# A change to a kernel

A Trainium2 kernel in raw Bass. Each change is traced through the code before it is run; then its result is given, and at the end why.

## The inputs

From the reference program:

~~~python
D_MODEL = 1024
BATCH = 1
SEQ = 512
DEPTH = 1
DN_HEADS = 4
DN_HEAD_DIM = 128
DN_WIDTH = DN_HEADS * DN_HEAD_DIM
DN_CONV = 5
DN_CHUNK = 64
N_DIR = 2
SWA_Q_HEADS = 8
SWA_KV_HEADS = 2
SWA_HEAD_DIM = 64
SWA_WIDTH = SWA_Q_HEADS * SWA_HEAD_DIM
SWA_KV_WIDTH = SWA_KV_HEADS * SWA_HEAD_DIM
WINDOW = 128
BLOCK = 128
ROPE_THETA = 10000.0
EPS = 1e-6
MIX_WIDTH = DN_WIDTH + SWA_WIDTH
SPLITS = (DN_WIDTH, DN_WIDTH, DN_WIDTH, DN_WIDTH, N_DIR * DN_HEADS, N_DIR * DN_HEADS,
          SWA_WIDTH, SWA_KV_WIDTH, SWA_KV_WIDTH, SWA_WIDTH)
IN_WIDTH = 4 * DN_WIDTH + 2 * N_DIR * DN_HEADS + 2 * SWA_WIDTH + 2 * SWA_KV_WIDTH
MIX_WIDTH_2 = D_MODEL
ATT_WIDTH = MIX_WIDTH_2 // 2
GMLP_WIDTH = MIX_WIDTH_2 - ATT_WIDTH
ATT_HEAD_DIM = 64
N_ATT_HEADS = ATT_WIDTH // ATT_HEAD_DIM
N_GMLP_GROUPS = 8
GMLP_GROUP_DIM = GMLP_WIDTH // N_GMLP_GROUPS
CHUNK = 128
Q_BLOCK = 128
D_FF = 2816
CONV_WIDTH = 3
Q_END = ATT_WIDTH
K_END = 2 * ATT_WIDTH
V_END = 3 * ATT_WIDTH
def setup_inputs(seed=0):
    out = dict(first_inputs(seed))
    for name, value in second_inputs(seed + 1).items():
        if name != "x":
            out[name + "_2"] = value
    return out
def setup_inputs(seed=0):
    import zlib
    import numpy as np
    out = dict(_drawn_inputs(seed))
    spreads = {}
    factors = {'norm_w': 3.627,
     'dn_out_norm_w': 5.81,
     'swa_q_norm_w': 8.0,
     'swa_k_norm_w': 8.0,
     'swa_sinks': 8.0,
     'norm_mix_g_2': 3.922,
     'gmlp_norm_g_2': 31.745,
     'norm_ffn_g_2': 13.064,
     'conv_b_2': 27.709,
     'norm_final_g_2': 21.596,
     'b_spatial_2': 4.2,
     'b_forget_2': 3.957}
    for name, (base, spread) in spreads.items():
        noise = np.random.default_rng([zlib.crc32(name.encode()), seed]).standard_normal(out[name].shape)
        drawn = base * np.exp(spread * noise) if base else spread * noise
        out[name] = __import__('jax').numpy.asarray(drawn.astype(out[name].dtype))
    for name, factor in factors.items():
        out[name] = (out[name] * factor).astype(out[name].dtype)
    return out
~~~

## The kernel

This version passes the check below. Parts that the changes do not touch are left out, as marked.

~~~python
import math
import numpy as np
import concourse.bass as bass
from concourse import mybir
F32 = mybir.dt.float32
F32R = mybir.dt.float32r
BF16 = mybir.dt.bfloat16
ALU = mybir.AluOpType
ACT = mybir.ActivationFunctionType
AX = mybir.AxisListType
KB = 1024
BASE = 16512
# ... lines 13 to 65 left out
def const_tile():
# ... lines 67 to 75 left out
    put("ones", 1.0)
# ... lines 77 to 106 left out
    def then_inc(self, sem, n):
        return self
# ... lines 109 to 112 left out
class Mark:
# ... lines 114 to 116 left out
    def up(self, key):
        self.n += 1
        assert self.value.setdefault(key, self.n) == self.n, (self.sem.name, key)
        return self.sem
    def at(self, key):
        return self.sem, self.value.get(key, 1)
# ... lines 123 to 125 left out
    def wait_ge(self, sem, value):
        if self.seen.get(sem.name, 0) < value:
            self.seen[sem.name] = value
            self.e.wait_ge(sem, value)
class Ring:
    def __init__(self, emptied, held, at):
        self.emptied, self.held, self.at = emptied, held, at
    def over(self, ids):
        self.ids, self.i = list(ids), 0
    def take(self, key, by, hold=False):
# ... lines 136 to 139 left out
        assert key not in self.at, key
        self.at[key] = (b, self.emptied[b])
# ... lines 142 to 146 left out
def program(nc, x, xt, wflat, cfd, ppd, prd, wsd, tbd, seld, out):
    psum = [nc.alloc_psum_tensor(f"bank{i}", [128, 512], F32) for i in range(8)]
    def sb(name, shape, dt, kb):
        return nc.alloc_sbuf_tensor_at(name, shape, dt, offset=BASE + int(round(kb * KB)))
    NS = 4
    RAW = [sb(f"raw{i}", [128, 1024], F32, 4 * i) for i in range(NS)]
    WH = [sb(f"wh{i}", [128, 1024], F32R, 16 + 4 * i) for i in range(NS)]
    WL = [sb(f"wl{i}", [128, 1024], F32R, 32 + 4 * i) for i in range(NS)]
    C0 = 48
    CT = sb("consts", [128, NCF], F32, C0)
    PT_ = sb("pparams", [128, NPP], F32, C0 + 12)
    RT = sb("rparams", [128, NPR], F32, C0 + 13.125)
    GAIN = sb("gain", [128, 1024], F32, C0 + 16.25)
    NUb = sb("nub", [128, 128], BF16, C0 + 20.25)
    IDb = sb("idb", [128, 128], BF16, C0 + 20.75)
    M3 = sb("m3", [128, 384], F32, C0 + 21)
    CE = sb("ceps", [128, 2], F32, C0 + 22.5)
    small_at = [C0 + 22.625]
    def small(name, cols, shape=None):
        t = sb(name, shape or [128, cols], F32, small_at[0])
        small_at[0] += ((cols * 4 + 31) // 32 * 32) / KB
        assert small_at[0] <= C0 + 28
        return t
    Z0 = C0 + 28
    def zb(name, shape, dt, kb):
        n = 1
        for s in shape[1:]:
            n *= s
        assert kb + n * (2 if dt == BF16 else 4) / KB <= 131.8, name
        return sb(name, shape, dt, Z0 + kb)
    def cf(name, i=0):
        a, w = CF[name]
        return CT[:, a + 128 * i:a + 128 * (i + 1)] if name == "LM" else CT[:, a:a + w]
# ... lines 180 to 189 left out
    XT = zb("xt", [128, 8, 512], F32, 48)
    RB = zb("rb", [128, 512], F32, 116)
    XS1 = zb("xs1", [128, 4, 1024], F32, 88)
    QK = zb("qk", [128, 8, 512], F32, 48)
    VC = zb("vc", [128, 4, 512], F32, 64)
# ... lines 195 to 200 stand in the diff
    R1 = zb("r1", [128, 512], F32, 122)
    R2 = zb("r2", [128, 512], F32, 124)
    SQQ = zb("sqq", [128, 4, 512], F32, 72)
    SQK = zb("sqk", [128, 4, 128], F32, 80)
    TURN = {what: zb("turn" + what, [128, 2, 4, 64], F32, at) for what, at in (("q", 118), ("k", 120))}
    QHL = [sb(f"qhl{h}", [128, 512], F32R, 2 * h) for h in range(8)]
# ... lines 207 to 209 left out
    SS = [small(f"ss{i}", 4) for i in range(3)]
# ... lines 211 to 214 left out
    BETA, NBETA, NGC, GG, SPA, SPB, GC, GL, EG, EGL, EL, NBEG = (g4(n) for n in (
# ... lines 216 to 219 left out
    SSK = small("ssk", 8, [128, 4, 2])
# ... lines 221 to 231 left out
    def work(i, *at):
        at = dict(zip(("XZ", "DD", "MR", "DT"), at))
# ... lines 234 to 250 left out
    WORK = [work(0, *four_at(zb, 32)), work(1, *four_at(sb, 16)), work(2, *four_at(sb, 32)),
            work(3, (zb, (112, 124)), two_at(zb, 108), two_at(sb, C0 + 16.25), two_at(zb, 104))]
# ... lines 253 to 257 left out
    SCAN = [dict(VB=zb("vb0", [128, 512], F32, 68), KD=zb("kd0", [128, 512], F32, 36),
                 VN=zb("vn0", [128, 512], F32, 40), S=zb("s0", [128, 512], F32, 112)),
            dict(VB=zb("vb1", [128, 512], F32, 70), KD=zb("kd1", [128, 512], F32, 46),
                 VN=zb("vn1", [128, 512], F32, 66), S=zb("s1", [128, 512], F32, 124))]
    WS = sb("ws", [128, 8, 128], F32, C0 + 3)
    TB = sb("tb", [128, 896], F32, C0 + 7)
    SEL = sb("sel", [96, 8, 128], BF16, C0 + 7)
    C3 = sb("c3", [96, 512], BF16, C0 + 10.5)
# ... lines 266 to 302 left out
    def mark(name):
        marks.append(Mark(nc, name))
        return marks[-1]
    const_set = mark("const_set")
    w_hi, w_lo, dense = mark("w_hi"), mark("w_lo"), mark("dense")
# ... lines 308 to 314 stand in the diff
    proj = mark("proj")
    inv_p, inv_a, inv_v, inv_g = mark("inv_p"), mark("inv_a"), mark("inv_v"), mark("inv_g")
    scan_p, scan_a, scan_v, scan_g = mark("scan_p"), mark("scan_a"), mark("scan_v"), mark("scan_g")
    swa_p, swa_a, swa_v, swa_g = mark("swa_p"), mark("swa_a"), mark("swa_v"), mark("swa_g")
    dn_a, dn_v, dn_g = mark("dn_a"), mark("dn_v"), mark("dn_g")
    resid = mark("resid")
    fg_p, fg_a, fg_v = mark("fg_p"), mark("fg_a"), mark("fg_v")
    fa_p, fa_a, fa_v, fa_g, fa_l = mark("fa_p"), mark("fa_a"), mark("fa_v"), mark("fa_g"), mark("fa_l")
    qk_hi, qk_lo, v_lo = mark("qk_hi"), mark("qk_lo"), mark("v_lo")
    gm_p, gm_a, gm_v, gm_g = mark("gm_p"), mark("gm_a"), mark("gm_v"), mark("gm_g")
    ffn_a, ffn_v, act_hi, act_lo = mark("ffn_a"), mark("ffn_v"), mark("act_hi"), mark("act_lo")
    fin_a, fin_v, fin_g = mark("fin_a"), mark("fin_v"), mark("fin_g")
# ... lines 327 to 350 left out
    G, BI = Ring(emptied, held, BANK), Ring(emptied, held, BANK)
    do = lambda *a: ORDER.append(a)
    issued = [NS, 0]
    last_split = [27]
    def w_ahead(u):
        u = min(u, last_split[0], NU - 1)
        while issued[1] <= u:
# ... lines 358 to 360 left out
            do("prep", issued[1])
# ... lines 362 to 365 left out
    def split(which, tb, half):
        G.take((which, tb, half), (x_lo, (which, tb, half)))
        do("split", which, tb, half)
# ... lines 369 to 384 left out
    G.over(range(8))
    do("begin")
    issued[1] = 1
    for k in range(8):
        if k < 2:
            do("prep_half", k)
        do("x_split", k)
        if k % 2:
            w_ahead(k // 2)
    for tb in range(4):
        do("stat", 0, tb)
        do("scale", 0, tb)
    do("masks")
    for u0, by in ((U_Q, lambda tb: (proj, ("q", tb))), (U_KV, lambda tb: (proj, ("v", tb)))):
        for tb in range(4):
            G.take(("tok", u0, tb), by(tb))
        for i in range(4):
# ... lines 402 to 406 left out
            if u0 == U_KV:
                do("rope_sq", i)
# ... lines 409 to 411 left out
        if u0 == U_Q:
            do("rope_tables")
            G.take("rb", (norm_a, "rb"))
            do("rms_row")
    def qk_norm():
        for j in range(8):
            G.take(("qsum", j), (qk_a, ("ln", j)))
            do("qsum", j)
            yield
        for j in range(8):
            do("qexp", j)
# ... lines 423 to 429 left out
    def gates():
# ... lines 431 to 433 left out
        do("gate2")
        yield
    def rope_turn(ids):
        for i in ids:
            G.take(("rope", i), (rope_v, ("lo", i, 1)))
            do("rope_t", i)
            yield
    def invert(cb):
# ... lines 442 to 449 left out
        do("inv_m", cb)
# ... lines 451 to 456 left out
        do("inv_mt", cb)
# ... lines 458 to 463 left out
        for lvl in range(1, 7):
            take(("x", lvl), (inv_v, ("x", cb, lvl)))
            do("inv_x", cb, lvl)
            if lvl == 2:
                do("inv_tri", cb)
            if lvl == 4:
                do("inv_causal", cb)
# ... lines 471 to 473 left out
            do("inv_d", cb, lvl)
# ... lines 475 to 477 left out
        do("inv_x7", cb)
# ... lines 479 to 483 left out
    def swa():
        pieces = 32
        for n in range(pieces + 2):
# ... lines 487 to 497 left out
            if 0 <= n - 2 < pieces:
                do("swa_o", n - 2)
# ... lines 500 to 503 left out
    for j in range(12):
# ... lines 505 to 509 left out
        if j < 9:
            do("conv_rms", j)
            do("conv_copy", j)
        if j:
            do("conv", j - 1)
            do("silu", j - 1)
        if j == 0:
            do("gate_dt")
        if j == 2:
            do("gate_beta")
        if j >= 9:
            do("conv_rms", j)
# ... lines 522 to 526 left out
        if 2 <= j <= 9:
            do("square", j - 2)
        if j in (1, 4):
            step(g2)
    do("conv", 11)
    do("silu", 11)
    G.over((0, 1, 2, 3))
    g1 = in_turn(qk_norm(), *(g for i in range(4) for g in (rope_turn((i,)), to_tokens("v", (i,)))), rope_turn((4,)), to_tokens("k"))
    PREP = {(0, 2): U_SZ + 2, (1, 1): U_SZ + 3, (1, 3): U_Z, (2, 2): U_Z + 1, (3, 0): U_Z + 2, (4, 0): U_Z + 3}
    def tok_pieces(u0, name):
        ids, i = G.ids, G.i
        G.over((0, 1, 2, 3))
        for tb in range(4):
            G.take(("tok", u0, tb), (proj, (name, tb)))
        G.ids, G.i = ids, i
        for n in range(16):
            k, tb = n // 4, n % 4
            do("tok_b", u0, k, "n0", SLOT0, 512, tb)
            if (u0 - U_SZ + k, tb) in PREP:
                w_ahead(PREP[u0 - U_SZ + k, tb])
            if k == 3 and u0 == U_SZ:
                do("tok_end", u0, tb)
# ... lines 549 to 556 stand in the diff
    BI.over((4,))
    gi = [invert(cb) for cb in range(4)]
    gs = swa()
    decays = [(cb, d) for cb in EARLY + LATE for d in range(2)]
    for n in tok_pieces(U_Z, "z"):
# ... lines 562 to 567 left out
        if 7 <= n < 15:
            do("inv_mb", *decays[n - 7])
        if n in (12, 14):
            step(gi[EARLY[n // 2 - 6]])
        if n == 13:
            BANK[("swa", 5)] = (5, emptied[5])
            G.over((6, 7))
            step(gs)
    assert not step(g1)
    for b in (4, 6, 7):
        BANK[("swa", b)] = (b, emptied[b])
    BI.over((0, 1, 2, 3))
# ... lines 580 to 593 left out
    for g in gi:
        assert not step(g)
# ... lines 596 to 600 left out
    BI.over(range(8))
    G = BI
    def take_at(b, key, by):
        BI.over((b,))
# ... lines 605 to 656 left out
    do("z_gain")
# ... lines 658 to 664 left out
    BI.over((2, 4))
    split("m1", 0, 1)
    split("m1", 1, 1)
    scan_qs(1, 3)
    scan_vn(1, 3)
    BI.over((0, 2))
    split("m1", 2, 1)
    split("m1", 3, 1)
# ... lines 673 to 679 left out
    BI.over((2, 4, 0, 1))
# ... lines 681 to 910 left out
    for tb in range(4):
        do("down_last", tb)
        do("finish", tb)
    do("end")
    def x_at(X, which, tb, half):
        slot = slot_of[which]
        a, d_ = slot[half * 4], slot[half * 4 + 2]
        ts = slice(tb * 128, (tb + 1) * 128)
        if slot[half * 4 + 3] == a + 3:
            return X[:, a:a + 4, ts]
        return X[:].rearrange("p (a b) n -> p a b n", b=2)[:, a // 2:d_ // 2 + 1:(d_ - a) // 2, :, ts]
# ... lines 922 to 934 left out
    def sync_engine(e):
        on = On(e)
# ... lines 937 to 949 left out
        def begin():
# ... lines 951 to 972 left out
        def b2_load():
# ... lines 974 to 977 left out
            on.wait_ge(*rope_v.at("ko"))
# ... lines 979 to 995 left out
        def finish(tb):
# ... lines 997 to 1001 left out
        return dict(begin=begin, load=load, x_again=x_again, b2_load=b2_load, twice=twice, gain=gain, finish=finish, end=end)
    def pool_engine(e):
        on = On(e)
        def prep(u):
            n = widths[u]
            on.wait_ge(*w_hi.at(u))
            if u == U_F:
                lo = slice(32, 40)
                wh, raw = (t_[:].rearrange("p (k c) -> p k c", c=128)[:, :, lo] for t_ in (WH[u % NS], RAW[u % NS]))
                e.tensor_tensor(wh, raw, wh.bitcast(F32), ALU.subtract).then_inc(w_lo.up(u), 1)
                return
            e.tensor_tensor(WL[u % NS][:, 0:n], RAW[u % NS][:, 0:n], WH[u % NS][:, 0:n].bitcast(F32), ALU.subtract).then_inc(w_lo.up(u), 1)
        def prep_half(k):
            on.wait_ge(*w_hi.at(0 if k else "first"))
# ... lines 1016 to 1021 stand in the diff
            on.wait_ge(*inv_v.at(("mb0", cb, d)))
            e.tensor_tensor(h3(mb), h3(mb), bc4((cf("SL"), cf("SU"))[d]), ALU.mult).then_inc(inv_g.up(("mb1", cb, d)), 1)
            if d:
                on.wait_ge(*inv_g.at(("mb1", cb, 1)))
                both = W["MB"][0][:]
                e.tensor_tensor(both, both, mb, ALU.add).then_inc(inv_g.up(("mb", cb)), 1)
        def inv_first(cb):
            W = WORK[cb]
            on.wait_ge(*inv_g.at(("m", cb)))
            for d in range(2):
                e.tensor_tensor(h3(W["DD"][:, lower(d)]), h3(raw(cb)), bc4(cf("LM", d)), ALU.mult).then_inc(
                    inv_g.up(("dd", cb, 0, d)), 1)
        def inv_d(cb, lvl):
# ... lines 1035 to 1040 left out
        def inv_tri(cb):
# ... lines 1042 to 1045 left out
            for d in (1, 0):
                e.tensor_tensor(h3(MP[cb][:, d, :]), h3(raw(cb)), bc4(cf(("triL", "triU")[d])), ALU.mult).then_inc(
                    inv_g.up(("mp", cb, d)), 1)
        def inv_x7(cb):
            W = WORK[cb]
            on.wait_ge(*const_set.at("half"))
            for d in range(2):
# ... lines 1053 to 1055 left out
                e.tensor_tensor(h3(W["NH"][d][:]), h3(W["DT"][:, upper(d)].bitcast(F32)), bc4(HALF[:]), ALU.subtract).then_inc(
                    inv_g.up(("nh", cb, d)), 1)
        def inv_causal(cb):
            for d in range(2):
                at = h3(AT[cb][:, d, :])
                on.wait_ge(*inv_v.at(("a0", cb, d)))
                e.tensor_tensor(at, at, bc4(cf(("triU", "triL")[d])), ALU.mult).then_inc(inv_g.up(("a", cb, d)), 1)
        def inv_m(cb):
            r = h3(raw(cb))
            on.wait_ge(*inv_v.at(("m0", cb)))
            e.tensor_tensor(r, r, bc4(cf("ident")), ALU.add).then_inc(inv_g.up(("m", cb)), 1)
        def z_gain():
# ... lines 1068 to 1072 left out
        def swa_o(n):
# ... lines 1074 to 1101 left out
        def fa_low(j):
            on.wait_ge(*x_hi.at(("m2", j)))
            e.tensor_tensor(XL[:, j, :], ATT[:, j, :], XH[:, j, :].bitcast(F32), ALU.subtract).then_inc(fa_l.up(j), 1)
        def gm_w():
            on.wait_ge(s_b2, 48)
            for half in range(2):
                w4 = WS[:, 4 * half:4 * half + 4, :]
                e.tensor_tensor(w4, w4, bc4(cf("triU")), ALU.mult).then_inc(gm_g.up(("w", half)), 1)
        def gm_sq(n):
            on.wait_ge(*proj.at(("vg", n)))
            on.wait_ge(*fg_v.at("lo"))
            if n > 1:
                on.wait_ge(*gm_v.at(("ss", n - 2)))
            e.tensor_tensor(VSQ[n % 2][:], VG[:, n, :], VG[:, n, :], ALU.mult).then_inc(gm_g.up(("sq", n)), 1)
        def gm_gain(tb):
            on.wait_ge(*gm_v.at(("ss", 3)))
            on.wait_ge(s_params, 32)
            e.tensor_tensor(VG[:, tb, :], VG[:, tb, :], pr("gmlp_norm_g_2"), ALU.mult).then_inc(gm_g.up(("gain", tb)), 1)
        def finish(tb):
            if tb == 3:
# ... lines 1122 to 1128 stand in the diff
        def act(out_, in_, f, up, **k):
            return e.activation(out_, in_, f, **k).then_inc(up, 1)
        def begin():
            e.dma_start(RAW[0][:, 0:512], unit0[:, 0:512]).then_inc(s_w_first, 16)
            e.dma_start(PT_[:, 0:8], ppd[:, 0:8]).then_inc(s_gain, 16)
            e.dma_start(CT[:, 0:128], cfd[:, 0:128]).then_inc(s_ident, 16)
            on.wait_ge(*const_set.at("eps"))
            act(CE[:, 1:2], eps, ACT.Sqrt, norm_a.up("table"))
        def prep_half(k):
            on.wait_ge(*(s_w[0] if k else s_w_first, 16))
            act(WH[0][:, k * 512:(k + 1) * 512], RAW[0][:, k * 512:(k + 1) * 512], ACT.Copy, w_hi.up(0 if k else "first"))
        def x_split(k):
            on.wait_ge(s_gain, 16)
            on.wait_ge(s_xt[k], 16)
            act(XH[:, k, :], XT[:, k, :], ACT.Copy, x_hi.up(("n0", k)), scale=pp("norm_w", k))
# ... lines 1144 to 1147 left out
        def prep(u):
# ... lines 1149 to 1156 left out
        def stat(i, tb):
# ... lines 1158 to 1162 left out
            act(XS[:, tb, :], H[:, tb, :], ACT.Square, norm_a.up(("ss", i, tb)), accum_out=SS[i][:, tb:tb + 1])
            on.wait_ge(*norm_a.at(("ss", i, tb)))
            act(RS[i][:, tb:tb + 1], SS[i][:, tb:tb + 1], ACT.Sqrt, norm_a.up(("rms", i, tb)), bias=eps, scale=1.0 / D)
        def split(which, tb, half):
# ... lines 1167 to 1175 left out
        def conv_copy(j):
            b, _ = BANK[("ch", U_CH + j)]
            dst = QK[:, j, :] if j < 8 else VC[:, j - 8, :]
            on.wait_ge(*conv_v.at((j, 0)))
            on.wait_ge(s_params, 32)
            act(dst, psum[b][:, :], ACT.Copy, conv_a.up(j), scale=pp("dn_conv_w", j * 5 + 2))
        def silu(j):
            dst = QK[:, j, :] if j < 8 else VC[:, j - 8, :]
            on.wait_ge(*conv_v.at((j, 4)))
            act(dst, dst, ACT.Silu, conv_s.up(j))
# ... lines 1186 to 1192 stand in the diff
            act(SL8[j][:], psum[b][:, :], ACT.Ln, qk_a.up(("ln", j)), bias=eps)
        def qexp(j):
            on.wait_ge(*qk_a.at(("ln", j)))
            on.wait_ge(*const_set.at("lnq"))
            act(SL8[j][:], SL8[j][:], ACT.Exp, qk_a.up(("exp", j)), scale=-0.5, bias=LNQ[:] if j < 4 else 0.0)
        def to_tok(what, cb):
            b, _ = BANK[(what, cb)]
            on.wait_ge(*tok_p.at((what, cb)))
            on.wait_ge(*qk_v.at(7))
            act((VT if what == "v" else KT)[:, cb, :], psum[b][:, :], ACT.Copy, tok_a.up((what, cb)))
        def gate1():
# ... lines 1204 to 1208 left out
            for d in range(2):
                act(BETA[:, d], bl[:, d], ACT.Exp, gate_a.up(("beta", d)), scale=-1.0)
            on.wait_ge(*gate_v.at("abs"))
            act(SPB[:], SPB[:], ACT.Exp, gate_a.up("exp"), scale=-1.0)
            on.wait_ge(*gate_a.at("exp"))
            act(SPB[:], SPB[:], ACT.Ln, gate_a.up("ln"), bias=1.0)
        def gate2():
# ... lines 1216 to 1220 left out
        def rope_sq(tb):
            on.wait_ge(*proj.at(("q", tb)))
            act(SQQ[:, tb, :], SWR[:, tb, 128:640], ACT.Square, rope_a.up(("sq", tb)))
        def rope_root(tb):
            on.wait_ge(*rope_v.at(("ss", tb)))
            act(SSQ[:, tb, :], SSQ[:, tb, :], ACT.Sqrt, rope_a.up(("root", tb)), bias=eps, scale=1.0 / 64)
        def rope_keys():
            on.wait_ge(*proj.at(("k", 3)))
            act(SQK[:], SWR[:, :, 0:128], ACT.Square, rope_a.up("sqk"))
            on.wait_ge(*rope_v.at("ssk"))
            act(SSK[:], SSK[:], ACT.Sqrt, rope_a.up("rootk"), bias=eps, scale=1.0 / 64)
# ... lines 1232 to 1247 left out
        def tok_end(u0, tb):
# ... lines 1249 to 1251 left out
            r = dict(scale=RS[0][:, tb:tb + 1])
# ... lines 1253 to 1273 left out
        def inv_decay(cb, d):
# ... lines 1275 to 1278 left out
            act(ee, ee, ACT.Exp, inv_a.up(("ee", cb, d)), scale=-1.0)
# ... lines 1280 to 1291 left out
        def inv_d(cb, lvl):
# ... lines 1293 to 1297 left out
        def swa_e(n):
# ... lines 1299 to 1301 left out
            act(PM[n % 2][:, 0:nk], PM[n % 2][:, 0:nk], ACT.Exp, swa_a.up(("p", n)), bias=MX[:, qb, h:h + 1], scale=-1.0,
# ... lines 1303 to 1312 left out
        def kd_first(d):
# ... lines 1314 to 1317 left out
            for h in range(4):
                act(hs(SCAN[d]["KD"], h), hs(KT[:, cb, :], h), ACT.Copy, scan_a.up(("kd", d) if h == 3 else ("kd", d, h)),
                    scale=EGL[:, d, cb, h:h + 1])
# ... lines 1321 to 1333 left out
        def scan_oq(d, r):
            if o_first(d, r):
# ... lines 1336 to 1338 left out
                for h in range(4):
                    act(hs(O[:, cb, :], h), hs(psum[b], h), ACT.Copy, scan_a.up(("oq", d, r) if h == 3 else ("oq", d, r, h)),
                        scale=EG[:, d, cb, h:h + 1])
        def dn_sq(cb):
# ... lines 1343 to 1346 left out
            on.wait_ge(*dn_a.at(("sq", cb, 3)))
# ... lines 1348 to 1360 left out
        def gelu(u0, tb):
# ... lines 1362 to 1364 left out
            if u0 == U_U2:
                on.wait_ge(*gm_v.at(("ss", 3)))
            act(X[:, tb, :], psum[b][:, :], ACT.Gelu_apprx_tanh, proj.up((name, tb)))
        def qk2(j, what):
# ... lines 1369 to 1374 left out
            for i, half in ((0, slice(0, 64)), (1, slice(64, 128))):
                act(X[j % 2][half, i, :], psum[b][half, :], ACT.Copy, qk_hi.up((name, j, i)), scale=1.0 if what else 0.125)
# ... lines 1377 to 1401 left out
        def gm_root():
            on.wait_ge(*gm_v.at(("ss", 3)))
            act(VSS[:], VSS[:], ACT.Sqrt, gm_a.up("root"), bias=eps, scale=1.0 / 64)
        def up_post(j):
            for half, T_, c in ((0, TA, j), (1, TGG, 22 + j)):
# ... lines 1407 to 1413 left out
                act(T_[j % 2][:], psum[b][:, :], ACT.Identity, ffn_a.up((j, half)), scale=pp("conv_w_2", 88 + c), bias=pp("conv_b_2", c))
# ... lines 1415 to 1423 left out
        def finish(tb):
            for n in range(2):
                on.wait_ge(*fin_v.at(("h", tb, n)))
                on.wait_ge(*dense.at((U_DOWN - 1, 0)))
                act(OUT[:, tb, n * 512:(n + 1) * 512], H[:, tb, n * 512:(n + 1) * 512], ACT.Square, fin_a.up(("sq", tb, n)),
                    accum_out=SF[:, tb, n:n + 1])
            on.wait_ge(*fin_v.at(("ss", tb)))
            act(SF[:, tb, 2:3], SF[:, tb, 2:3], ACT.Sqrt, fin_a.up(("rms", tb)), bias=eps, scale=1.0 / D)
            if tb == 3:
                on.wait_ge(*fin_g.at("hg"))
                on.wait_ge(*fin_v.at(("r", 3)))
                act(OUT[:, 3, 0:512], HG[:], ACT.Copy, fin_a.up("out"), scale=SF[:, 3, 2:3])
# ... lines 1436 to 1439 left out
        return dict(begin=begin, x_split=x_split, rms_row=rms_row, prep=prep, prep_half=prep_half, stat=stat, split=split, conv_copy=conv_copy, silu=silu, square=square, qsum=qsum, qexp=qexp, to_tok=to_tok,
                    gate1=gate1, gate2=gate2, rope_sq=rope_sq, rope_root=rope_root, rope_keys=rope_keys, rope_t=rope_t, tok=tok, tok_end=tok_end, z_silu=z_silu, inv_decay=inv_decay, inv_mr=inv_mr,
                    inv_x=inv_x, inv_d=inv_d, swa_e=swa_e, swa_t=swa_t, kd_first=kd_first, scan_v=scan_vn, scan_av=scan_av, scan_oq=scan_oq,
                    dn_sq=dn_sq, forget=forget, cum_a=cum_a, gelu=gelu, qk2=qk2, fa_exp=fa_exp, fa_t=fa_t, fa_o=fa_o_, fa_split=fa_split,
                    gm_root=gm_root, up_post=up_post,
                    a_prep=a_prep, finish=finish)
    def vector_engine(e):
        on = On(e)
        def tt(out_, a, b, op, up):
            return e.tensor_tensor(out_, a, b, op).then_inc(up, 1)
        def ts(out_, a, s1, s2, op0, up, *op1):
            return e.tensor_scalar(out_, a, s1, s2, op0, *op1).then_inc(up, 1)
        def stt(out_, a, s, b, op0, op1, up):
            return e.scalar_tensor_tensor(out_, a, s, b, op0, op1).then_inc(up, 1)
        def begin():
            e.memset(CE[:, 0:1], EPS).then_inc(const_set.up("eps"), 1)
            e.memset(ZERO[:], 0.0).then_inc(const_set.up("zero"), 1)
        def x_split(k):
            on.wait_ge(*x_hi.at(("n0", k)))
            stt(XL[:, k, :], XT[:, k, :], pp("norm_w", k), XH[:, k, :].bitcast(F32), ALU.mult, ALU.subtract, x_lo.up(("n0", k)))
        def scale(i, tb):
# ... lines 1461 to 1468 left out
        def split(which, tb, half):
            b, _ = BANK[(which, tb, half)]
            on.wait_ge(*x_hi.at((which, tb, half)))
            tt(x_at(XL, which, tb, half), x_from(b, which), x_at(XH, which, tb, half).bitcast(F32), ALU.subtract,
               x_lo.up((which, tb, half)))
        def masks():
            on.wait_ge(s_const, 16)
            on.wait_ge(s_ident, 16)
            ts(NUb[:], cf("SU"), NEG, None, ALU.mult, const_set.up("nu"))
            ts(M3[:, 0:128], cf("SL"), NEG, None, ALU.mult, const_set.up("m3a"))
            e.memset(M3[:, 128:256], 0.0).then_inc(const_set.up("m3b"), 1)
# ... lines 1480 to 1485 stand in the diff
        def conv_rms(j):
            p = psum[BANK[("ch", U_CH + j)][0]]
            on.wait_ge(*norm_a.at("rb"))
            on.wait_ge(*dense.at((U_CH + j, 0)))
            tt(p[:, :], p[:, :], RB[:], ALU.mult, conv_v.up((j, 0)))
        def conv(j):
            b, _ = BANK[("ch", U_CH + j)]
            dst = QK[:, j, :] if j < 8 else VC[:, j - 8, :]
            on.wait_ge(*conv_a.at(j))
            for n, i in enumerate((0, 1, 3, 4)):
                lo, hi, sh = max(0, 2 - i), min(T, T + 2 - i), i - 2
                if n:
# ... lines 1498 to 1503 stand in the diff
        def gate_dt():
            dch = lambda ap: ap.rearrange("p c (d h) -> p d c h", d=2)
            dl = dch(BD[:, :, 8:16])
            on.wait_ge(*proj.at(("bd", 3)))
            on.wait_ge(s_params, 32)
# ... lines 1509 to 1513 left out
        def gate_beta():
            on.wait_ge(*gate_a.at(("beta", 1)))
            ts(BETA[:], BETA[:], 1.0, None, ALU.add, gate_v.up("b1"))
# ... lines 1517 to 1519 left out
            ts(NBETA[:], BETA[:], -1.0, None, ALU.mult, gate_v.up("nbeta"))
            on.wait_ge(*gate_v.at("abs"))
            ts(SPA[:], SPA[:], 0.0, None, ALU.max, gate_v.up("pos"))
# ... lines 1523 to 1529 left out
        def gate2():
# ... lines 1531 to 1536 left out
            tt(EGL[:], GL[:], GC[:], ALU.subtract, gate_v.up("egl"))
            ts(NGC[:], GC[:], -1.0, None, ALU.mult, gate_v.up("ngc"))
# ... lines 1539 to 1543 left out
        def rope_tables():
            on.wait_ge(s_const, 16)
            on.wait_ge(s_params, 32)
            cs, sn = (cf(n).rearrange("p (t d) -> p t d", d=64) for n in ("cos", "sin"))
            for what in "qk":
                w = pr(f"swa_{what}_norm_w").unsqueeze(1).broadcast_to([128, 4, 64])
                t_ = TURN[what]
                tt(t_[:, 0], cs, w, ALU.mult, rope_v.up((what, "cos")))
                for o, i in HALVES:
                    tt(t_[:, 1, :, o:o + 32], sn[:, :, o:o + 32], w[:, :, i:i + 32], ALU.mult, rope_v.up((what, "sin", o)))
        def rope_sq(tb):
            on.wait_ge(*rope_a.at(("sq", tb)))
            e.tensor_reduce(SSQ[:, tb, :], SQQ[:, tb, :].rearrange("p (h d) -> p h d", d=64), AX.X, ALU.add).then_inc(
                rope_v.up(("ss", tb)), 1)
        def rope_root(tb):
            on.wait_ge(*rope_a.at(("root", tb)))
            e.reciprocal(SSQ[:, tb, :], SSQ[:, tb, :]).then_inc(rope_v.up(("r", tb)), 1)
        def rope(tb):
# ... lines 1562 to 1564 left out
            on.wait_ge(*rope_v.at(("r", tb)))
            tt(x, x, SSQ[:, tb, :].unsqueeze(2).broadcast_to([128, 8, 64]), ALU.mult, rope_v.up(("s", tb)))
            on.wait_ge(*rope_v.at(("s", tb)))
            tt(r1, x, table(0), ALU.mult, rope_v.up(("c", tb)))
            for o, i in HALVES:
                tt(r2[:, :, o:o + 32], x[:, :, i:i + 32], table(1)[:, :, o:o + 32], ALU.mult, rope_v.up(("sn", tb, o)))
            on.wait_ge(*rope_v.at(("sn", tb, 32)))
            tt(x.rearrange("p (i g) d -> p g i d", g=2), r1.rearrange("p (g i) d -> p g i d", g=2),
               r2.rearrange("p (g i) d -> p g i d", g=2), ALU.add, rope_v.up(("qo", tb)))
        def rope_keys():
            on.wait_ge(*rope_a.at("sqk"))
            e.tensor_reduce(SSK[:], SQK[:].rearrange("p t (h d) -> p t h d", d=64), AX.X, ALU.add).then_inc(rope_v.up("ssk"), 1)
        def rope_k():
# ... lines 1578 to 1580 left out
            e.reciprocal(SSK[:], SSK[:]).then_inc(rope_v.up("rk"), 1)
            on.wait_ge(*rope_v.at("rk"))
            tt(krows, krows, SSK[:].unsqueeze(3).broadcast_to([128, 4, 2, 64]), ALU.mult, rope_v.up("sk"))
            on.wait_ge(*rope_v.at("sk"))
            tt(r1, krows, table(0), ALU.mult, rope_v.up("ck"))
            for o, i in HALVES:
                tt(r2[:, :, :, o:o + 32], krows[:, :, :, i:i + 32], table(1)[:, :, :, o:o + 32], ALU.mult, rope_v.up(("snk", o)))
            on.wait_ge(*rope_v.at(("snk", 32)))
            tt(krows, r1, r2, ALU.add, rope_v.up("ko"))
        def rope_t(i):
            b, _ = BANK[("rope", i)]
            for g in range(2):
                rows = slice(64 * g, 64 * g + 64)
                on.wait_ge(*rope_a.at(("hi", i, g)))
                if i < 4:
                    q = QHL[4 * g + i]
                    tt(q[64 - 64 * g:128 - 64 * g, :], psum[b][rows, :], q[rows, :].bitcast(F32), ALU.subtract, rope_v.up(("lo", i, g)))
                else:
                    for half in range(2):
                        at = slice(64 * half, 64 * half + 64)
                        tt(KLL[g][at, :], psum[b][rows, :], KHH[g][at, :].bitcast(F32), ALU.subtract,
                           rope_v.up(("lo", i, g) if half else ("lo2", i, g)))
# ... lines 1603 to 1609 left out
        def inv_mb(cb, d):
# ... lines 1611 to 1622 left out
        def inv_m(cb):
# ... lines 1624 to 1630 left out
        def inv_mt(cb):
# ... lines 1632 to 1640 left out
        def inv_d(cb, lvl):
# ... lines 1642 to 1652 left out
        def inv_x7(cb):
# ... lines 1654 to 1665 left out
        def swa_s(n):
# ... lines 1667 to 1671 left out
            on.wait_ge(*const_set.at("nsink"))
# ... lines 1673 to 1679 left out
        def swa_o(n):
# ... lines 1681 to 1715 left out
                    e.tensor_copy(hs(W["S"], h), hs(psum[b], h)).then_inc(up, 1)
# ... lines 1717 to 1749 left out
        def tok(u0, i, which, ks, n):
# ... lines 1751 to 1753 left out
            if i == 3 and u0 == U_V2:
                for tb in range(4):
# ... lines 1756 to 1759 left out
                    tt(v4[:, :, 1, 0:64], p4[:, :, 1], v4[:, :, 1, 64:128].bitcast(F32), ALU.subtract, v_lo.up((tb, 1)))
        def resid_(u0, tb, n):
            add_h(u0, tb, n, (u0 + 3, tb))
        def fa_const():
            on.wait_ge(*rope_v.at("ko"))
            e.memset(C3[:], 0.0).then_inc(fg_v.up("c3"), 1)
        def forget():
# ... lines 1767 to 1773 left out
            ts(LF[:], LF[:], 0.0, None, ALU.min, fg_v.up("neg"))
            on.wait_ge(*fg_v.at("neg"))
            on.wait_ge(*fg_a.at("ln"))
            tt(LF[:], LF[:], LG[:], ALU.subtract, fg_v.up("lf"))
        def cum_b():
# ... lines 1779 to 1785 left out
            tt(LG[:], LF[:], hi, ALU.subtract, fg_v.up("d1"))
# ... lines 1787 to 1791 left out
            tt(LG[:], LG[:], LF[:], ALU.subtract, fg_v.up("d2"))
# ... lines 1793 to 1796 left out
        def qk2(j, what):
# ... lines 1798 to 1801 left out
            if what == 0:
                q = QS[j % 2]
                on.wait_ge(*qk_hi.at(("q", j, 0)))
                stt(q[64:128, 0, :], top, 0.125, q[0:64, 0, :].bitcast(F32), ALU.mult, ALU.subtract, qk_lo.up(("q", j, 0)))
                on.wait_ge(*qk_hi.at(("q", j, 1)))
                stt(q[0:64, 1, :], bot, 0.125, q[64:128, 1, :].bitcast(F32), ALU.mult, ALU.subtract, qk_lo.up(("q", j)))
            else:
                k, l = KH2[j % 2], KL2[j % 2]
                on.wait_ge(*qk_hi.at(("k", j, 0)))
                tt(l[0:64, 0, :], top, k[0:64, 0, :].bitcast(F32), ALU.subtract, qk_lo.up(("k", j, 0)))
                on.wait_ge(*qk_hi.at(("k", j, 1)))
                tt(l[64:128, 1, :], bot, k[64:128, 1, :].bitcast(F32), ALU.subtract, qk_lo.up(("k", j)))
# ... lines 1814 to 1822 left out
        def fa_t(n):
# ... lines 1824 to 1827 left out
            tt(pt_at(PTL, qb), pt_from(n), pt_at(PTH, qb).bitcast(F32), ALU.subtract, fa_v.up(("pt", n)))
# ... lines 1829 to 1833 left out
        def fa_last():
            on.wait_ge(*x_hi.at(("m2", 3)))
            tt(XL[:, 3, :], ATT[:, 3, :], XH[:, 3, :].bitcast(F32), ALU.subtract, x_lo.up(("m2", 3)))
        def gm_sum(n):
            on.wait_ge(*gm_g.at(("sq", n)))
            e.tensor_reduce(VSS[:, n, :], VSQ[n % 2][:].rearrange("p (g n) -> p g n", g=8), AX.X, ALU.add).then_inc(gm_v.up(("ss", n)), 1)
# ... lines 1840 to 1867 left out
        def a_prep(k):
            on.wait_ge(*act_hi.at(k))
            tt(AL[k % NA][:], AC[:, k, :], AH[k % NA][:].bitcast(F32), ALU.subtract, act_lo.up(k))
        def finish(tb):
# ... lines 1872 to 1877 left out
            on.wait_ge(*fin_a.at(("sq", tb, 1)))
            tt(rr, SF[:, tb, 0:1], SF[:, tb, 1:2], ALU.add, fin_v.up(("ss", tb)))
            on.wait_ge(*fin_a.at(("rms", tb)))
            e.reciprocal(rr, rr).then_inc(fin_v.up(("r", tb)), 1)
            on.wait_ge(*fin_v.at(("r", tb)))
            on.wait_ge(s_gain, 64)
# ... lines 1884 to 1890 stand in the diff
                    fa_norm=fa_norm, fa_t=fa_t, fa_o=fa_o_, fa_last=fa_last, gm_sum=gm_sum, gm_rec=gm_rec, gm_norm=gm_norm, gm=gm, up_post=up_post, a_prep=a_prep,
                    finish=finish)
    def tensor_engine(e):
        on = On(e)
        def mm(o, l, r_, start, stop, part=False):
            return e.matmul(o, l, r_, start=start, stop=stop, skip_group_check=part)
        def mm3(o, lh, ll, rh, rl, start, stop):
            mm(o, lh, rh, start, False)
            mm(o, lh, rl, False, False)
            return mm(o, ll, rh, False, stop)
        def tr(o, in_):
            return e.transpose(o, in_, cf("ident")[0:in_.shape[0], 0:in_.shape[0]])
# ... lines 1903 to 1907 left out
        def split(which, tb, half):
# ... lines 1909 to 1939 left out
        def narrow(which):
# ... lines 1941 to 1943 left out
            for k in range(8):
# ... lines 1945 to 1947 left out
                mm(p[:, :], WH[u % NS][:, c], XH[:, k, :], k == 0, False)
                t = mm(p[:, :], WH[u % NS][:, c], XL[:, k, :], False, k == 7)
# ... lines 1950 to 1983 left out
        def begin():
            on.wait_ge(*const_set.at("zero"))
            for _ in range(3):
                mm(psum[7][:, :], ZERO[:, 0:128], ZERO[:], True, True)
# ... lines 1988 to 2015 left out
                    on.wait_ge(*x_lo.at(("n2", tb, k // 4)))
                c = slice(k * 128, (k + 1) * 128)
                t = mm3(p[:, tsl], WH[u % NS][:, c], WL[u % NS][:, c], XH[:, k, tsl], XL[:, k, tsl], k == 0, k == 7)
            if half:
                t.then_inc(dense.up((u, 0)), 1)
# ... lines 2021 to 2028 stand in the diff
                on.wait_ge(*conv_s.at(11))
            else:
                on.wait_ge(*qk_v.at(7))
            for h in range(4):
                t = tr(hs(p, h), (VC[:, h, cb * 128:(cb + 1) * 128] if what == "v" else QK[:, 4 + h, cb * 128:(cb + 1) * 128]))
            t.then_inc(tok_p.up((what, cb)), 1)
        def gate2():
# ... lines 2036 to 2038 left out
            mm(p[:, 0:16], cf("triU"), fl(GG[:, 0]), True, True)
            mm(p[:, 16:32], cf("triL"), fl(GG[:, 1]), True, True)
            mm(p[:, 32:64], cf("ones"), GG[:].rearrange("p d c h -> p (d c h)"), True, True).then_inc(gate_p.up("sum"), 1)
        def rope_t(i):
            p = bank(("rope", i))
            for tb in range(4):
                on.wait_ge(*rope_v.at("ko" if i == 4 else ("qo", tb)))
# ... lines 2046 to 2055 left out
        def inv_k(cb):
            cs = slice(cb * 128, (cb + 1) * 128)
            p = bank(("inv", cb, "k"))
            on.wait_ge(*qk_v.at(7))
            for h in range(4):
                t = mm(hs(p, h), QK[:, 4 + h, cs], QK[:, 4 + h, cs], True, True)
            t.then_inc(inv_p.up(("k", cb)), 1)
        def inv_q(cb):
            cs = slice(cb * 128, (cb + 1) * 128)
            p = bank(("inv", cb, "q"))
            for h in range(4):
                t = mm(hs(p, h), QK[:, 4 + h, cs], QK[:, h, cs], True, True)
            t.then_inc(inv_p.up(("q", cb)), 1)
        def inv_mt(cb):
# ... lines 2070 to 2074 left out
        def wide(p, l, r_, h):
            c = slice(h * 128, h * 128 + (192 if h < 3 else 128))
            return mm(p[:, c], sub(l, h), r_[:, c], True, True, True)
        def inv_x(cb, lvl):
# ... lines 2079 to 2082 left out
            for h in range(4):
                n = 128 if h == 3 else 192 if lvl < 6 else 256
                t = mm(p[:, h * 128:h * 128 + n], sub(W["MR"], h), mixed(W["DT"], 1 << lvl, h, n), True, True, True)
            t.then_inc(inv_p.up(("x", cb, lvl)), 1)
        def inv_d(cb, lvl):
# ... lines 2088 to 2095 left out
        def inv_x7(cb):
            W = WORK[cb]
            for d in range(2):
# ... lines 2099 to 2101 left out
                for h in range(4):
                    t = mm(hs(p, h), MP[cb][:, d, h * 128:(h + 1) * 128], sub(W["DT"][:, upper(d)], h).bitcast(F32), True, True)
# ... lines 2104 to 2113 left out
        def swa_s(n):
# ... lines 2115 to 2120 left out
            else:
                p = bank(("swa", 5))
                on.wait_ge(*rope_v.at(("lo", 4, 1)))
            for K, last in ((KHH[g], False), (KLL[g], True)):
                t = mm(p[:, 0:nk], QHL[h][:, qb * 128:(qb + 1) * 128], K[:, k0 * 128:k0 * 128 + nk], not last, last)
# ... lines 2126 to 2137 left out
        def swa_o(n):
# ... lines 2139 to 2204 left out
        def fa_s(n):
# ... lines 2206 to 2209 left out
            if n < 2:
                bank(("fa", FA_S[n]))
                on.wait_ge(*fg_v.at("sel"))
                on.wait_ge(*const_set.at("id"))
# ... lines 2214 to 2222 left out
            mm(p[:, nk - 128:nk], IDb[:], NUb[:], False, True, True).then_inc(fa_p.up(("s", n)), 1)
# ... lines 2224 to 2279 left out
        return dict(begin=begin, split=split, ch=ch, narrow=narrow, ch_part=ch_part, tok=tok, tok_first=tok_first, tok_a=tok_a, tok_b=tok_b, last0=last0, last=last, pair=pair, qsum=qsum, to_tok=to_tok,
                    gate2=gate2, rope_t=rope_t, inv_decay=inv_decay, inv_k=inv_k, inv_q=inv_q, inv_mt=inv_mt, inv_x=inv_x, rms_row=rms_row,
                    inv_d=inv_d, inv_x7=inv_x7, inv_t=inv_t, swa_s=swa_s, swa_t=swa_t, swa_o=swa_o, scan_ks=scan_ks, scan_qs=scan_qs, scan_v=scan_vn,
# ... lines 2283 to 2313 left out
        at, w = PP[name]
# ... lines 2315 to 2324 left out
    return dict(x=x, xt=np.ascontiguousarray(x[0].T), wflat=pack_weights(mats), cf=const_tile(), pp=pp, pr=pr, ws=ws,
                tb=tri_big(), sel=sel_tile())
# ... lines 2327 to 2339 left out
~~~

## The check

Each version is built for the chip and then run in the instruction-level simulator with its race detector on. The run must end, and the outputs must be finite and agree with the reference within bounds. A version can fail by a data race, a semaphore race, a deadlock, NaN or inf, wrong values, a read of memory that it has not written, or a refusal by the build. The simulator fills memory that was never written with NaN and refuses most reads of bytes that still belong to an earlier tile. The race detector takes semaphore waits and drains, with what follows from them, as order. Queue order serves between TensorE's matmuls and transposes, except in the row-tile case below; on another engine it does not order a compute instruction's write after an earlier compute instruction's read, whatever the distance. It also counts as data races, when nothing orders them, two engines on one PSUM bank and 32-partition quadrant, reads included; two matmuls from different row tiles of one tiling mode into one bank and quadrant; and two Pool instructions in which different Q7 cores both read or both write the same 16 partitions, the cores being counted from each operand's start partition. A wait on an engine's compute instruction covers its earlier compute instructions. Most reads of SBUF or PSUM bytes last written under another tensor's name are refused, padding included.

## Change 1, to the kernel above

~~~diff
--- before.py
+++ after.py
@@ -195,6 +195,10 @@
     KT = zb("kt", [128, 4, 512], F32, 72)
     VT = zb("vt", [128, 4, 512], F32, 80)
     SL8 = [zb(f"sl{j}", [128, 512], F32, 72 + 2 * j) for j in range(8)]
+    SQH = [zb(f"sqh{j}", [128, 512], F32R, 32 + 2 * j) for j in range(8)]
+    ONES = sb("onesr", [128, 128], F32R, small_at[0])
+    small_at[0] += 0.5
+    SQL = [zb(f"sql{j}", [128, 512], F32R, 72 + 2 * j) for j in range(8)]
     MIX = zb("mix", [128, 4, 1024], F32, 88)
     SWR = zb("swr", [128, 4, 640], F32, 104)
     SV = zb("sv", [128, 4, 128], F32, 114)
@@ -308,7 +312,7 @@
     norm_a, norm_v, norm_p = mark("norm_a"), mark("norm_v"), mark("norm_p")
     turned, x_hi, x_lo = mark("turned"), mark("x_hi"), mark("x_lo")
     conv_a, conv_v, conv_s = mark("conv_a"), mark("conv_v"), mark("conv_s")
-    qk_p, qk_a, qk_v = mark("qk_p"), mark("qk_a"), mark("qk_v")
+    qk_p, qk_a, qk_v, qk_g, sq_v = mark("qk_p"), mark("qk_a"), mark("qk_v"), mark("qk_g"), mark("sq_v")
     tok_p, tok_a = mark("tok_p"), mark("tok_a")
     gate_p, gate_a, gate_v = mark("gate_p"), mark("gate_a"), mark("gate_v")
     rope_p, rope_a, rope_v = mark("rope_p"), mark("rope_a"), mark("rope_v")
@@ -549,8 +553,11 @@
             if k == 3 and u0 == U_Z:
                 do("tok_end", u0, tb)
             yield n
-    G.over((6, 7, 5, 4))
+    G.over((6, 7, 4, 5))
     for n in tok_pieces(U_SZ, "sz"):
+        if n < 4:
+            do("sq_low", 2 * n)
+            do("sq_low", 2 * n + 1)
         if 3 <= n < 9:
             step(g1, 2)
     G.over((6, 7, 5))
@@ -1016,6 +1023,10 @@
             cols = slice(k * 512, (k + 1) * 512)
             e.tensor_tensor(WL[0][:, cols], RAW[0][:, cols], WH[0][:, cols].bitcast(F32), ALU.subtract).then_inc(
                 w_lo.up(0 if k else "first"), 1)
+        def square(j):
+            on.wait_ge(*conv_s.at(j))
+            on.wait_ge(*rope_v.at(("ss", 3) if j < 4 else "ssk"))
+            e.tensor_tensor(SL8[j][:], QK[:, j, :], QK[:, j, :], ALU.mult).then_inc(qk_g.up(j), 1)
         def inv_mb(cb, d):
             W = WORK[cb]
             mb = W["MB"][d][:]
@@ -1122,7 +1133,7 @@
                 on.wait_ge(*fin_v.at(("h", 3, 0)))
                 on.wait_ge(s_gain, 64)
                 e.tensor_tensor(HG[:], H[:, 3, 0:512], GAIN[:, 0:512], ALU.mult).then_inc(fin_g.up("hg"), 1)
-        return dict(finish=finish, prep=prep, prep_half=prep_half, inv_mb=inv_mb, inv_m=inv_m, inv_mt=inv_first, inv_d=inv_d, inv_tri=inv_tri, inv_x7=inv_x7, inv_causal=inv_causal, z_gain=z_gain, swa_o=swa_o,
+        return dict(finish=finish, square=square, prep=prep, prep_half=prep_half, inv_mb=inv_mb, inv_m=inv_m, inv_mt=inv_first, inv_d=inv_d, inv_tri=inv_tri, inv_x7=inv_x7, inv_causal=inv_causal, z_gain=z_gain, swa_o=swa_o,
                     vb_first=vb_first, scan_vb=scan_vb, scan_kd=scan_kd, gm_w=gm_w, gm_sq=gm_sq, gm_gain=gm_gain, fa_norm=fa_norm, fa_low=fa_low)
     def scalar_engine(e):
         on = On(e)
@@ -1186,7 +1197,7 @@
         def square(j):
             on.wait_ge(*conv_s.at(j))
             on.wait_ge(*rope_v.at(("ss", 3) if j < 4 else "ssk"))
-            act(SL8[j][:], QK[:, j, :], ACT.Square, qk_a.up(("sq", j)))
+            act(SQH[j][:], QK[:, j, :], ACT.Square, qk_a.up(("sq", j)))
         def qsum(j):
             b, _ = BANK[("qsum", j)]
             on.wait_ge(*qk_p.at(j))
@@ -1480,6 +1491,7 @@
             ts(M3[:, 256:384], cf("SU"), NEG, None, ALU.mult, const_set.up("m3"))
             e.tensor_copy(IDb[:], cf("ident")).then_inc(const_set.up("id"), 1)
             ts(HALF[:], cf("ident"), 0.5, None, ALU.mult, const_set.up("half"))
+            ts(ONES[:], cf("ones"), 1.0, None, ALU.mult, const_set.up("ones"))
             e.memset(LNQ[:], -0.5 * math.log(128.0)).then_inc(const_set.up("lnq"), 1)
             on.wait_ge(s_params, 32)
             ts(NSINK[:], pr("swa_sinks"), -1.0, None, ALU.mult, const_set.up("nsink"))
@@ -1498,6 +1510,10 @@
                     on.wait_ge(*conv_v.at((j, n)))
                 stt(dst[:, lo:hi], psum[b][:, lo + sh:hi + sh], pp("dn_conv_w", j * 5 + i), dst[:, lo:hi], ALU.mult, ALU.add,
                     conv_v.up((j, n + 1)))
+        def sq_low(j):
+            on.wait_ge(*qk_a.at(("sq", j)))
+            on.wait_ge(*qk_g.at(j))
+            tt(SQL[j][:], SL8[j][:], SQH[j][:].bitcast(F32), ALU.subtract, sq_v.up(j))
         def qexp(j):
             on.wait_ge(*qk_a.at(("exp", j)))
             tt(QK[:, j, :], QK[:, j, :], SL8[j][:], ALU.mult, qk_v.up(j))
@@ -1884,7 +1900,7 @@
             for n in range(tb // 3, 2):
                 c = slice(n * 512, (n + 1) * 512)
                 stt(OUT[:, tb, c], H[:, tb, c], rr, GAIN[:, c], ALU.mult, ALU.mult, fin_v.up(("out", tb, n)))
-        return dict(begin=begin, x_split=x_split, conv_rms=conv_rms, scale=scale, split=split, masks=masks, conv=conv, qexp=qexp, gate_dt=gate_dt, gate_beta=gate_beta, gate2=gate2, rope_tables=rope_tables, rope_sq=rope_sq,
+        return dict(begin=begin, x_split=x_split, conv_rms=conv_rms, scale=scale, split=split, masks=masks, conv=conv, sq_low=sq_low, qexp=qexp, gate_dt=gate_dt, gate_beta=gate_beta, gate2=gate2, rope_tables=rope_tables, rope_sq=rope_sq,
                     rope_root=rope_root, rope=rope, rope_keys=rope_keys, rope_k=rope_k, rope_t=rope_t, inv_decay=inv_decay, inv_mb=inv_mb, inv_q=inv_q, inv_m=inv_m,
                     inv_mt=inv_mt, inv_x=inv_x, inv_d=inv_d, inv_x7=inv_x7, inv_t=inv_t, swa_s=swa_s, swa_o=swa_o,
                     scan_ks=scan_ks, scan_s=scan_s, scan_oq=scan_oq, scan_out=scan_out, dn_mul=dn_mul, tok=tok, resid=resid_, fa_const=fa_const, forget=forget, cum_b=cum_b, qk2=qk2, fa_s=fa_s,
@@ -2021,8 +2037,11 @@
         def qsum(j):
             p = bank(("qsum", j))
             on.wait_ge(s_const, 16)
+            on.wait_ge(*const_set.at("ones"))
             on.wait_ge(*qk_a.at(("sq", j)))
-            mm(p[:, :], cf("ones"), SL8[j][:], True, True).then_inc(qk_p.up(j), 1)
+            mm(p[:, :], ONES[:], SQH[j][:], True, False)
+            on.wait_ge(*sq_v.at(j))
+            mm(p[:, :], ONES[:], SQL[j][:], False, True).then_inc(qk_p.up(j), 1)
         def to_tok(what, cb):
             p = bank((what, cb))
             if what == "v":
~~~

### Trace

1. The hunks in order.
- Allocation: `SQH[j]` at Z0+32+2j KB, `ONES` [128,128] F32R at `small_at[0]`, which grows by 0.5 KB, and `SQL[j]` on the bytes of `SL8[j]` (Z0+72+2j).
- Marks: new `qk_g` and `sq_v`.
- Order: `G.over((6, 7, 4, 5))`, and two `sq_low` per piece for n < 4 of `U_SZ`.
- Pool: `square(j)` writes `SL8[j]`, increments `qk_g`, and enters the dictionary.
- Scalar: `square` writes `SQH[j]`.
- Vector: `ONES` is made in `masks`; `sq_low(j)` writes `SQL[j]`; the dictionary gains it.
- Tensor: `qsum` becomes two F32R matmuls with waits on `"ones"` and `sq_v`.

2. Size and placement of `SQH`. Each is 512*4 = 2048 bytes per partition. Tensor j=0 covers Z0+32..34, j=3 covers 38..40, j=7 covers 46..48. `QK` starts at Z0+48, so there is no overlap above. The lines that place `XH`, `XL` and `H` are left out. The printed `work(0, *four_at(zb, 32))` starts at 32, and `SCAN` places `KD0` at 36, `VN0` at 40 and `KD1` at 46. The work tiles are written while `tok_pieces(U_Z, "z")` still needs the split input, so the live projection operands cannot be in the bytes those tiles use. Whether some short-lived tensor is in 32..48 during the convolutions is not printed.

3. Are writes of `SQH` ordered behind earlier users of those bytes? `square(j)` on Scalar waits `conv_s.at(j)`, an increment of a later Scalar instruction than `stat`. That wait covers all earlier Scalar work, including reads. It also follows, through `conv_v.at((j, 4))`, Vector's convolution. A reader such as `stat` would be covered. No printed line contradicts this.

4. Are the later tiles of `WORK[0]` ordered after the reads of `SQH`? Readers are Vector (`sq_low`) and Tensor (`qsum`). `step(g1, 2)` runs at n = 3, 4, 5, 6, 7, 8, twelve steps. The first eight are `qsum` 0..7, done at n = 6. Scalar's `qsum(7)` waits `qk_p.at(7)`, the last matmul, which itself follows `sq_v` 7. The decay list is built only after the `U_SZ` loop, and `inv_mb` starts at n = 7 of `U_Z`. Scalar's queue then already holds the wait on `qk_p` 7. Vector's later work follows `qexp`, which waits on `("exp", j)`, behind the `Ln`. Pool's `inv_mb` waits `inv_v.at(("mb0", cb, d))`. These paths close the overlap by transitivity. The body of `inv_decay` is partly left out, but its Scalar position is behind that wait.

5. `SL8` written by Pool. What was in Z0+72..88? `SQQ` is 4*512*4 = 8 KB at 72..80, `SQK` is 2 KB at 80..82. For j < 4 Pool waits `("ss", 3)`, Vector's last reduction of `SQQ`; for j >= 4 it waits `"ssk"`, the reduction of `SQK`. The Scalar writes of both precede those reductions. `conv_s.at(j)` further covers earlier Scalar instructions. Closed by the two waits in the new `square`.

6. Pool's legality and core split. Operands are SBUF F32, no PSUM. Every operand starts at partition 0 with 128 partitions, so each core keeps its own 16 partitions, the same as `prep`. It reads `QK[:, j, :]` after `conv_s`, the final writer of that slice before the norm.

7. Chain over `SL8`/`SQL` bytes, j = 0, 4 and 7. Pool writes `SL8[j]` as `SL8`. `sq_low(j)` waits `qk_a ("sq", j)` and `qk_g j`, reads `SL8[j]` under the name it was written with, and writes the same addresses as `SQL[j]`, element over element. Tensor waits `sq_v j` and reads `SQL[j]`, last written under that name. Scalar waits `qk_p j` and writes `SL8[j]` with `Ln`; this follows both the Tensor read and the Vector read. `Exp` and Vector's multiply then read `SL8[j]`, now last written as `SL8`. No name is stale.
Does Vector's in-place write of `QK[:, j, :]` in `qexp` race with Pool's read? `on.wait_ge(*qk_g.at(j))` in `sq_low` stands earlier in Vector's queue. Scalar's read is covered by the `("sq", j)` wait.

8. `KT` at 72..80 and `VT` at 80..88 overwrite these bytes. `to_tok` on Scalar waits `qk_v.at(7)`, which follows all eight reads of `SL8`; the Tensor reads of `SQL` are behind the `qk_p` waits. Closed.

9. The matmul pair. The first has start true and stop false; the second start false and stop true; same 512 columns, same bank, no other matmul of Tensor's between. The Trainium skill (PSUM) states that the first matmul clears the bits and overwrites and that one without the flag adds where bits are set. `qk_p` is attached to the second, so Scalar's read comes after both. Operands are F32R on both sides, as in the projections.

10. Values. `SQH` is the square rounded to F32R; `SQL` is Pool's full fp32 square minus it, so a small difference between Scalar's Square and Pool's product also lands in the low part. The constant 1.0 is exact. The sum keeps nearly full precision.

11. `ONES`. The source `cf("ones")` comes with `s_const`, waited in `masks`. `put("ones", 1.0)` supplies it. `const_set` is incremented by Vector in the shown places, in fixed order, and Tensor waits `"ones"`. Alignment: at the start `small_at[0]` is C0+22.625 KB, and all steps are multiples of 32 bytes. Limit: the small area from 22.625 to 28 KB is 5504 bytes, of which `ONES` takes 512. The other allocations are mostly left out (the `SS` trio is 96 bytes, the twelve gate tiles probably 128 each), so the total cannot be formed; `assert small_at[0] <= C0 + 28` would stop an overflow.

12. Can the order deadlock? `do("square", j)` now reaches Pool and Scalar at one place in `ORDER`; Scalar already made the same waits there, so they point to earlier entries. `sq_low` 0,1 come at n = 0 and 6,7 at n = 3, and the call stands before `step(g1, 2)` of n = 3, so `sq_v` 0 and 1 precede `qsum` 0 and 1. All squares were issued by j = 9 of the convolution loop. Pool's `prep` queued behind a `square` is only delayed, since that wait depends on earlier units alone.

13. Banks. `qsum` takes 6, 7, 4, 5, 6, 7, 4, 5 in place of 6, 7, 5, 4. `tok_pieces` saves and restores `ids` and `i` around its use of 0..3. Each take records `self.emptied[b]` into `BANK`, so later users of 4 and 5, such as `BI.over((4,))` and `("swa", 5)`, get the bank's last emptier. The shown mechanism follows the swap.

14. Semaphore meaning. `qk_g` is incremented only by Pool and `sq_v` only by Vector, each in rising j. `qk_a` keeps its old sequence. No second incrementer appears.

15. Weighing. No certain fault appears. The riskiest new access is `SQH` over the bytes of `WORK[0]`, closed by Scalar's wait on `qk_p.at(7)` before any decay work. What remains is an unseen tenant of Z0+32..48 during the convolutions and the unseen total of the small area. The forecast is a pass.

Verdict before the run: it passes the check (chance of passing: 82 in 100).

### Result

The version passed the check. It also gave the right result on a Trainium2 chip.

## Why change 1 passed

A near version failed with a data race:

~~~text
RaceCondition: Single-core race (core 0)
WRITE(onesr_95) without proper synchronization with prior op WRITE(rs0_129) which is DVE instruction #11, but this WRITE is only synchronized with DVE instructions through #1.
Prior Instruction I-2040 : DVE Reciprocal wait:S[norm_a]>=3 out=[dt.float32@rs0_129_set:[[4, 128], [1, 1]]] in=[dt.float32@rs0_129_set:[[4, 128], [1, 1]]]  update:S[norm_v]++1
[cut]
~~~

From that version to this one:

~~~diff
--- before.py
+++ after.py
@@ -198,5 +198,5 @@
     SQH = [zb(f"sqh{j}", [128, 512], F32R, 32 + 2 * j) for j in range(8)]
     ONES = sb("onesr", [128, 128], F32R, small_at[0])
-    assert small_at[0] + 0.5 <= C0 + 28
+    small_at[0] += 0.5
     SQL = [zb(f"sql{j}", [128, 512], F32R, 72 + 2 * j) for j in range(8)]
     MIX = zb("mix", [128, 4, 1024], F32, 88)
~~~

The change could most easily have broken in the placement of `ONES`. It is made with a bare `sb("onesr", [128, 128], F32R, small_at[0])`, which does not move the small allocator. The next line, `small_at[0] += 0.5`, does: 128 × 4 = 512 bytes = 0.5 KB. So later calls such as `SS = [small(f"ss{i}", 4) for i in range(3)]` start after `ONES`.

The near version had only `assert small_at[0] + 0.5 <= C0 + 28`. That tests the limit and reserves nothing, so the small tensors that follow began at the start of `ONES`. Its message names such a pair: a write of `onesr_95` against the earlier DVE Reciprocal write of `rs0_129`. The new writer is `ts(ONES[:], cf("ones"), 1.0, ...)` in `masks`, and `masks` follows `scale` in `ORDER`. The message says that this write is synchronized with DVE only through #1, while the Reciprocal is #11. Same-engine queue order does not count there.

The deciding rule, from the code and the message, is that two Vector writes to disjoint SBUF bytes need no order, while a later Vector write to shared bytes needs a wait or an explicit drain. The allocation of `rs0` is not printed; the message shows the overlap. `tok_end` still uses `RS[0]` after `masks`, so the near version's values were likely spoiled too (an inference: the message shows only the race).

The trace in hindsight. The forecast was right, but the trace passed over the deciding point. Step 1 notes that `small_at[0]` "grows by 0.5 KB", and step 11 checks alignment and the limit; neither says that the increment keeps `SS` and the later small tensors off the 512 bytes of `ONES`. Step 15 ranked `SQH` over `WORK[0]` as the riskiest access instead.

Steps 2 and 3 rested on left-out tenants of Z0+32..48, step 4 partly on the left-out `inv_decay`, and step 11 on an incomplete total with gate tiles "probably 128 each". The pass settles for the simulator that nothing there races, is read stale or exceeds the space; the right result on a chip supports the values.

To carry over. When a change places a tensor by hand at a running allocator's offset, check that the offset is advanced by the tensor's full size before the next allocation; a bound assertion reserves nothing, and same-engine queue order does not excuse the overlap in this check.
